# A change to a kernel

A Trainium2 kernel in raw Bass. Each change is traced through the code before it is run; then its result is given, and at the end why.

## The inputs

From the reference program:

~~~python
D_MODEL = 1024
BATCH = 1
SEQ = 256
DEPTH = 2
GRID_W = 64
CTX_LEN = 256
EPS = 1e-6
A_HEADS = 4
A_HEAD_DIM = 128
A_WIDTH = A_HEADS * A_HEAD_DIM
SHORT_CONV_W = 5
DELTA_CHUNK = 64
B_Q_HEADS = 8
B_KV_HEADS = 2
B_HEAD_DIM = 64
B_GROUP = B_Q_HEADS // B_KV_HEADS
B_WIDTH = B_Q_HEADS * B_HEAD_DIM
B_KV_WIDTH = B_KV_HEADS * B_HEAD_DIM
ROPE_AXIS_PAIRS = B_HEAD_DIM // 4
ROPE_THETA = 10000.0
Q_BLOCK = 128
OFF_Z_A = 3 * A_WIDTH
OFF_BA_A = OFF_Z_A + A_WIDTH
OFF_Q_B = OFF_BA_A + 4 * A_HEADS
OFF_K_B = OFF_Q_B + B_WIDTH
OFF_V_B = OFF_K_B + B_KV_WIDTH
HYB_IN_WIDTH = OFF_V_B + B_KV_WIDTH
MIX_WIDTH = A_WIDTH + B_WIDTH
CONF_WIDTH = D_MODEL
CONF_KERNEL = 31
FFN_HIDDEN = ((8 * D_MODEL + 3 * 256 - 1) // (3 * 256)) * 256
N_EVEN = (DEPTH + 1) // 2
N_ODD = DEPTH // 2
F32 = jnp.float32
DEPTH_2 = 1
CHUNK = 64
S5_WIDTH = 512
S5_GROUP = 16
S5_GROUPS = S5_WIDTH // S5_GROUP
S5_STATE = 64
CONV_WIDTH = 512
CONV_K = 3
ATTN_HEADS = 8
HEAD_DIM = 64
N_BRANCH = 3
def setup_inputs(seed=0):
    out = dict(first_inputs(seed))
    for name, value in second_inputs(seed + 1).items():
        if name != "x":
            out[name + "_2"] = value
    return out
def setup_inputs(seed=0):
    import zlib
    import numpy as np
    out = dict(_drawn_inputs(seed))
    spreads = {}
    factors = {'hyb_out_norm': 9.218,
     'hyb_q_norm': 8.0,
     'hyb_k_norm': 8.0,
     'conf_b_in': 6.629,
     'conf_dw_b': 4.382,
     'conf_ln_b': 7.177,
     'conf_b_out': 4.943,
     'b_gate_2': 8.0,
     's5_a_re_2': 64.0,
     's5_a_im_2': 34.496,
     's5_log_dt_2': 37.712,
     's5_b_re_2': 46.912,
     's5_b_im_2': 48.6,
     's5_c_re_2': 48.84,
     's5_c_im_2': 48.08}
    for name, (base, spread) in spreads.items():
        noise = np.random.default_rng([zlib.crc32(name.encode()), seed]).standard_normal(out[name].shape)
        drawn = base * np.exp(spread * noise) if base else spread * noise
        out[name] = __import__('jax').numpy.asarray(drawn.astype(out[name].dtype))
    for name, factor in factors.items():
        out[name] = (out[name] * factor).astype(out[name].dtype)
    return out
~~~

## The kernel

This version passes the check below. Parts that the changes do not touch are left out, as marked.

~~~python
from contextlib import ExitStack
import itertools
import numpy as np
import concourse.bass as bass
from concourse import mybir
F32 = mybir.dt.float32
F32R = mybir.dt.float32r
ALU = mybir.AluOpType
ACT = mybir.ActivationFunctionType
AXX = mybir.AxisListType.X
P = 128
D = 1024
T = 256
KT = D // P
TT = T // P
# ... lines 16 to 19 left out
AH, AHD = 8, 64
# ... lines 21 to 25 left out
HYB_T = 1296
HYB_TC = HYB_T // 4
CTX_T = 272
# ... lines 29 to 83 left out
def constants():
# ... lines 85 to 104 left out
    for name, v in (("cos", np.cos(ang)), ("sin", np.sin(ang) * sign)):
        out[name] = v.reshape(TT, P, AHD).transpose(1, 0, 2).reshape(P, -1)
    out["tvec"] = np.broadcast_to(np.concatenate([np.arange(16), 16 * np.arange(16)]), (P, 32))
    return np.concatenate([np.asarray(out[n], np.float32) for n, _ in CONSTS], 1)
# ... lines 109 to 128 left out
USE = {}
def take_y(name):
    before = BANKS.n[4:7]
    USE[name] = BANKS.take(7), before
# ... lines 133 to 136 left out
def beside(n):
    return [BANKS.take(next(_beside)) for _ in range(n)]
USE["hyb_f"] = [None] * 12
for _name, _c in HYB_CHUNKS:
    if _name == "hyb_t":
        USE["hyb_t", _c] = [BANKS.take(next(_hyb)) for _ in HYB_TILES[_c]]
    else:
        for _b in HYB_BLOCKS[_c]:
            USE["hyb_f"][_b] = BANKS.take(next(_hyb))
# ... lines 146 to 155 left out
NATT = AH * TT
USE["att_s"] = BANKS.turn(NATT, (0, 1))
USE["att_t"] = BANKS.turn(NATT, (2,))
USE["att_o"] = BANKS.turn(AH // 2, (3,))
for _l in ("p5", "q5", "p6", "q6"):
    USE[_l] = beside(2)
# ... lines 162 to 200 left out
USE["fa_s"] = BANKS.turn(NATT, (4, 5))
USE["fa_t"] = BANKS.turn(NATT, (7,))
# ... lines 203 to 211 left out
FFNS = {"ffn0": (3, 0, 0), "ffn1": (3, 3 * NF, NF - 1), "ff": (2, 6 * NF, 2 * NF - 2)}
DONE = []
CHUNKS_OF = {_name: _chunks for _name, _chunks, _ in STREAM}
CHUNKS_OF["mod1"] = NMOD
_used = 0
for _name, _j in ORDERED:
    _chunks = CHUNKS_OF[_name]
    if _name in FFNS:
        _parts, _before, _ = FFNS[_name]
# ... lines 221 to 242 left out
        DONE.append((_u[0], _u[1] + 1, 1))
BLOCKS3 = [(_name, _b) for _name, _n in (("in_a", 12), ("in_v", 4), ("in_b", 12), ("in_g", 24)) for _b in range(_n)]
# ... lines 245 to 250 stand in the diff
    ctx = ExitStack()
    w = {**w, "mod1": w_mod1}
    with ctx:
        def sb(name, n, dt=F32):
            return ctx.enter_context(nc.sbuf_tensor(name, [P, n], dt))
        def sb_both(name, n):
            with nc.sbuf_tensor(name, [P, n], F32) as plain:
                pass
# ... lines 259 to 289 left out
        yT_t = sb("yT", KT * T)
        yT = view(yT_t, 0, KT, T)
# ... lines 292 to 307 left out
        def bank(use):
            b = use[0] if isinstance(use, tuple) else use
            return psum[:, 512 * b:512 * b + 512]
# ... lines 311 to 341 left out
        ptok = view(tok_t, 0, TT, HYB_T - 512)
        pctx = view(tok_t, TT * (HYB_T - 512), TT, CTX_T)
# ... lines 344 to 346 left out
        att_pT = view(ring, 1536, 2, 4, T)
        att_p = view(ring, 3584, 3, 512)
        qbT = view(ring, 5120, 4, T)
        kbT = tok_t[:, 0:512]
        att_r, att_ss = stat(24), stat(24)
        att_max, att_sum = stat(NATT), stat(NATT)
        att_inv = stat(NATT)
# ... lines 354 to 360 left out
        blk_c, blk_v, blk_p = (view(arena, 14432, 32, BLK) for _ in range(3))
# ... lines 362 to 426 left out
        att_rs, att_mx, att_norm, att_half = sem("att_rs"), sem("att_mx"), sem("att_norm"), sem("att_half")
# ... lines 428 to 489 left out
        def wait_free(pe, use):
            if use[1]:
                pe.wait_ge(bank_free[use[0]], use[1])
        def wait_full(eng, use):
            eng.wait_ge(bank_full[use[0]], use[1] + 1)
        def wait_read(eng, use):
            eng.wait_ge(bank_free[use[0]], use[1] + 1)
        def filled(ins, use):
            ins.then_inc(bank_full[use[0]], 1)
        def freed(ins, use):
            ins.then_inc(bank_free[use[0]], 1)
        @block.sync
        def _(sp):
# ... lines 503 to 515 left out
            for name, n, _ in STREAM[3:]:
                c0 = FIRST[name]
                head = min(n, SLOTS)
                for j in range(head):
                    if name == "ffn0" and j == 0:
                        wait_read(sp, USE["att_o"][-1])
# ... lines 522 to 538 left out
        def _(pe):
            mm = nc.tensor.matmul
            def wait_ring(c, i=0):
                pe.wait_ge(ring_ready[SLOT_OF[c]], 16 * (TURN_OF[c] + 1) + 16 * i)
            def transposes(use, parts):
                wait_free(pe, use)
                for n, part in enumerate(parts):
                    last = nc.tensor.transpose(bank(use)[:, n * P:(n + 1) * P], part, ident)
                filled(last, use)
# ... lines 548 to 595 left out
            def out_rows(c0, lhs, p, wait=None, bias=False):
# ... lines 597 to 628 left out
            def ffn(name, n, p):
# ... lines 630 to 671 left out
                def block_out(j, i=0, stop=False):
# ... lines 673 to 675 left out
                    for t in range(TT):
                        hi, lo = (x[:, j % 2, t * P:(t + 1) * P] for x in (h_hi, h_lo))
                        for act_part, w_part in ((hi, w_hi), (hi, w_lo), (lo, w_hi)):
                            for half in range(2):
                                last = mm(Y[:, t, half * 512:half * 512 + 512], act_part,
# ... lines 681 to 685 left out
                    if stop:
                        filled(last, USE["y", p][0])
# ... lines 688 to 711 left out
            def hyb_tokens(c):
                wait_ring(CHUNK["hyb_t", c])
                wt = slot(CHUNK["hyb_t", c])
                for tile, use in zip(HYB_TILES[c], USE["hyb_t", c]):
                    wait_free(pe, use)
                    for k in range(KT):
                        if c == 3 and k % 2 == 0:
                            wait_read(pe, USE["norm1" if tile < TT else "norm0"][k // 2])
                        last = mm(bank(use)[:, 0:HYB_TC], aT[:, k, tile * P:(tile + 1) * P],
                                  wt[:, k * HYB_TC:(k + 1) * HYB_TC], start=(k == 0), stop=(k == KT - 1))
                    filled(last, use)
            def hyb_features(c, blocks):
                wait_ring(CHUNK["hyb_f", c])
                for b in blocks:
# ... lines 726 to 728 left out
                    filled(feature_block(use, slot(CHUNK["hyb_f", c])[:, (b % 3) * D:(b % 3 + 1) * D],
                                         lambda k: aT[:, k, 0:width]), use)
            def decay_logs(n):
# ... lines 732 to 734 left out
                mm(bank(use).rearrange("p (a b) -> p a b", a=NH), ident, bc_out(const(("neg_f", "neg_b")[d]), NH),
                   start=True, stop=False)
                for hh in range(NH):
                    at = 4 * d + hh
                    last = mm(bank(use)[:, hh * P:(hh + 1) * P], g[:, st, at:at + 1].to_broadcast([P, P]),
                              const(("le", "ge")[d]), start=False, stop=(hh == NH - 1))
                filled(last, use)
            def per_head(use, lhs, rhs, start=True, stop=True):
                for hh in range(NH):
                    last = mm(bank(use)[:, hh * P:(hh + 1) * P], lhs(hh), rhs(hh), start=True, stop=True)
# ... lines 745 to 754 left out
            for n, (name, d) in enumerate((("le", 0), ("ge", 1), ("gt", 0), ("lt", 1))):
                mm(bank(use)[:, 16 * n:16 * n + 16], const(name), g[:, :, 4 * d:4 * d + 4], start=True, stop=True)
            filled(mm(bank(use)[:, 64:96], ones, g_t, start=True, stop=True), use)
# ... lines 758 to 776 left out
            for st in range(4):
# ... lines 778 to 780 left out
                filled(per_head(use, kk, kk), use)
# ... lines 782 to 795 left out
            for t in range(TT):
                use = USE["kq"][t]
                wait_free(pe, use)
                filled(per_head(use, lambda hh: feat(kT[:, 0], t, hh), lambda hh: feat(qT, t, hh)), use)
# ... lines 800 to 805 left out
            def mods():
                for m in range(MOD_CTX, NMODS):
                    if m == NMOD:
                        yield
                        pe.wait_ge(mod_taken, 1)
# ... lines 811 to 846 stand in the diff
                wait_free(pe, use)
                x, xt = inverse_of(d)
                for m in range(16):
                    for src, dst in PAIRS[d]:
                        last = mm(bank(use)[rows_of_block(dst), BLK * m:BLK * (m + 1)],
# ... lines 852 to 858 stand in the diff
                wait_free(pe, use)
                x, xt = inverse_of(d)
                for m in range(16):
                    p = blk_p[:, 16 * d + m, :]
                    for src, dst in PAIRS[d]:
                        mm(bank(use)[rows_of_block(src), BLK * m:BLK * (m + 1)], p[rows_of_block(dst)],
                           xt[rows_of_block(dst), m, :], start=True, stop=True)
                    src, dst = PAIRS[d][d]
# ... lines 867 to 873 stand in the diff
            halves = (slice(0, 64), slice(64, 128))
            for half, use in enumerate(USE["p6"]):
                wait_free(pe, use)
                for m in range(8 * half, 8 * half + 8):
                    for d in range(2):
# ... lines 879 to 885 stand in the diff
                wait_free(pe, use)
                for m in range(8 * half, 8 * half + 8):
                    for d in range(2):
# ... lines 889 to 895 stand in the diff
                for d in range(2):
                    st = ORDER[d][s]
                    if s:
                        wait_read(pe, USE["ds", s - 1, d])
                        use = USE["ks", s, d]
                        wait_free(pe, use)
# ... lines 902 to 908 stand in the diff
                    use = USE["vn", s, d]
                    wait_free(pe, use)
                    filled(per_head(use, hs(XT, n), hs(r_st, d)), use)
                if s >= 2:
                    for d in range(2):
                        st = ORDER[d][s]
                        use = USE["os", s, d]
# ... lines 916 to 922 stand in the diff
                        pe.wait_ge(ktail_ready, 2 * s + d + 1)
                        use = USE["ds", s, d]
                        wait_free(pe, use)
                        filled(per_head(use, hs(kt_st, d), hs(vn_st, d)), use)
                if s >= 2:
                    for d in range(2):
                        wait_read(pe, USE["vn", s, d])
# ... lines 930 to 936 stand in the diff
            for t in range(TT):
                transposes(USE["y_t"][t], [ymix[:, t, hh * P:(hh + 1) * P] for hh in range(NH)])
            row_bc(0)
            pe.wait_ge(mod_taken, 2)
            for use in USE["y_t"] + USE["att_o"]:
                wait_read(pe, use)
            out_rows(FIRST["hyb_o"], yT, 0)
# ... lines 944 to 948 left out
            for c in range(8):
# ... lines 950 to 953 left out
                filled(feature_block(use, slot(c0 + c)[:, D:2 * D], lambda k: aT[:, k, 0:T], T), use)
            for n, c in enumerate(CONV_PE):
# ... lines 956 to 959 left out
                for k in range(CONF_K):
                    at = P * (k % 16)
                    last = mm(bank(use)[:, 0:T], tap_diags[n % 2][k // 16][:, at:at + P], cu[:, c, k:k + T],
                              start=(k == 0), stop=(k == CONF_K - 1))
                filled(last, use)
            for use in USE["conv31"]:
                wait_read(pe, use)
            for n, src in enumerate((cc, csq)):
# ... lines 968 to 970 left out
                for i, k in enumerate(order):
# ... lines 972 to 975 left out
                    last = mm(bank(use)[:, 0:T], ones, src[:, k, :], start=(i == 0), stop=(i == KT - 1))
                filled(last, use)
# ... lines 978 to 984 left out
            def projections():
                for name, b in BLOCKS3:
# ... lines 987 to 991 left out
                    if name == "in_v":
                        t = b % 2
                        for k in range(KT):
                            last = mm(bank(use)[:, 0:V2C], aT[:, k, t * P:(t + 1) * P],
                                      slot(c)[:, k * V2C:(k + 1) * V2C], start=(k == 0), stop=(k == KT - 1))
                        filled(last, use)
                    else:
                        filled(feature_block(use, slot(c)[:, (b % 3) * D:(b % 3 + 1) * D], lambda k: aT[:, k, 0:T],
                                             fresh=(5,) if (name, b) == ("in_a", 0) else ()), use)
                    yield
            filler = projections()
            for _ in range(4):
                next(filler)
# ... lines 1005 to 1009 left out
            def cum_k(n):
# ... lines 1011 to 1013 left out
                filled(mm(bank(use), ones, cdiag[:, n % 2, :], start=True, stop=True), use)
            def s5_in(i):
# ... lines 1016 to 1018 left out
                for part in range(2):
                    last = mm(bank(use)[:, part * T:(part + 1) * T], bT[r0:r0 + 32, part, blk, :],
                              uT[r0:r0 + 32, blk, :], start=True, stop=True)
                filled(last, use)
# ... lines 1023 to 1026 left out
            for i in range(S5T):
                next(filler)
                if i + 1 < S5T:
                    s5_in(i + 1)
                for _ in range(BESIDE[i] - 1):
                    next(filler)
# ... lines 1033 to 1037 left out
                for part in range(2):
                    last = mm(bank(use)[r0:r0 + 32, 0:T], c_bd[:, part, i, :], s_ri[:, i % 2, part, :],
                              start=(part == 0), stop=(part == 1))
                if i % 4 == 3:
                    filled(last, use)
                else:
                    last.then_inc(s5_part, 1)
                if i == 13:
# ... lines 1046 to 1048 left out
                    mm(bank(use)[:, 0:8], const("le"), logf[:, 0, :], start=True, stop=True)
                    mm(bank(use)[:, 8:16], ones, logf[:, 0, :], start=True, stop=False)
                    filled(mm(bank(use)[:, 8:16], const("le"), logf[:, 1, :], start=False, stop=True), use)
# ... lines 1052 to 1054 left out
                if i % 4 == 3:
                    next(filler)
# ... lines 1057 to 1059 left out
                    filled(mm(bank(use)[:, 0:T], glu[:, blk, :], y_a[:, blk, :], start=True, stop=True), use)
# ... lines 1061 to 1064 left out
            for n in range(NATT + 4):
                if n < NATT:
                    a, t = n // 2, n % 2
                    q0 = 64 * (a % 2)
                    use = USE["fa_s"][n]
                    wait_free(pe, use)
                    filled(mm(bank(use)[:, 0:(t + 1) * P], q2T[q0:q0 + 64, a // 2, t * P:(t + 1) * P],
                              k2T[q0:q0 + 64, a // 2, 0:(t + 1) * P], start=True, stop=True), use)
                    next(filler, None)
                if 2 <= n < NATT + 2:
# ... lines 1075 to 1077 left out
                if n >= 4 and n % 2 == 1:
# ... lines 1079 to 1083 left out
                    q0 = 64 * (a % 2)
# ... lines 1085 to 1118 left out
        def _(act):
# ... lines 1120 to 1129 left out
            def norm_stats(i):
                src = ybuf if i == 0 else h
                for t in range(TT):
# ... lines 1133 to 1139 left out
                    fn(nrm[:, t, :], src[:, t, :], ACT.Square, accum_out=nss[:, at:at + 1]).then_inc(norm_ss, 1)
                    act.wait_ge(norm_ss, at + 1)
                    fn(nsd[:, at:at + 1], nss[:, at:at + 1], ACT.Sqrt, scale=1.0 / D, bias=epsb[:, :]).then_inc(norm_sd, 1)
                    if t == 0 and i in (2, 4, 6):
                        row_copy(i - 1)
            def norm_evac(i, kps=(1, 3)):
                if i in (2, 4, 6):
                    for kp in (1, 3):
                        use = USE[f"norm{i}"][kp]
                        wait_full(act, use)
                        for j in range(2):
                            k = 2 * kp + j
                            last = fn(yT[:, k, :], bank(use)[:, j * T:(j + 1) * T], ACT.Identity,
                                      scale=ngain[:, i, k:k + 1], bias=nshift[:, i, k:k + 1])
                        freed(last, use)
                        wait_read(act, use)
                        fn(x_hi[:, 2 * kp:2 * kp + 2, :], yT[:, 2 * kp:2 * kp + 2, :], ACT.Copy).then_inc(x_rounded, 1)
                    return
                at = T if i == 0 else 0
                for kp in kps:
                    use = USE[f"norm{i}"][kp]
                    wait_full(act, use)
                    for j in range(2):
                        k = 2 * kp + j
                        last = fn(aT[:, k, at:at + T], bank(use)[:, j * T:(j + 1) * T], ACT.Identity,
                                  scale=ngain[:, i, k:k + 1], bias=nshift[:, i, k:k + 1])
# ... lines 1166 to 1172 left out
            def post_stats(p):
                use = USE["y", p][0]
                fn(act_tick[:, :], epsb[:, :], ACT.Sqrt)
                for t in range(TT):
# ... lines 1177 to 1181 left out
                    fn(nrm[:, t, 0:512], Y[:, t, 0:512], ACT.Square, accum_out=pss[:, 2 * at:2 * at + 1]).then_inc(post_ss, 1)
# ... lines 1183 to 1185 left out
                    fn(nrm[:, t, 512:D], Y[:, t, 512:D], ACT.Square,
                       accum_out=pss[:, 2 * at + 1:2 * at + 2]).then_inc(post_ss, 1)
                    act.wait_ge(post_ss, 2 * at + 2)
                    ch.sync()
                    fn(psd[:, at:at + 1], pss[:, 2 * at + 1:2 * at + 2], ACT.Sqrt, scale=1.0 / D,
                       bias=psm[:, at:at + 1]).then_inc(post_sd, 1)
            def split(name, j, todo, i=0):
                (parts, _, used), c = FFNS[name], CHUNK[name, j]
                uses = USE[name + "_up"] if parts == 3 else USE[name]
                for part in todo:
# ... lines 1196 to 1202 left out
                    fn(w_hi[j % 2][:, at], slot(c)[:, at], ACT.Copy).then_inc(split_hi, 1)
# ... lines 1204 to 1232 left out
            def tokens_evac(c):
                for tile, use in zip(HYB_TILES[c], USE["hyb_t", c]):
                    wait_full(act, use)
                    if tile >= TT:
                        freed(fn(pctx[:, tile - TT, :], bank(use)[:, HYB_TC - CTX_T:HYB_TC], ACT.Copy), use)
# ... lines 1238 to 1240 left out
                    if part:
                        last = fn(zgate[:, tile, at:at + part], bank(use)[:, 0:part], ACT.Copy)
                    if part < HYB_TC:
                        last = fn(ptok[:, tile, at + part - 512:at - 512 + HYB_TC], bank(use)[:, part:HYB_TC], ACT.Copy)
                    freed(last, use)
            def features_evac(blocks):
                for b in blocks:
# ... lines 1248 to 1250 left out
                    freed(fn(cin[:, b, 0:n, 2:T + 2], bank(use)[:, 0:n * T].rearrange("p (s t) -> p s t", s=n), ACT.Copy), use)
# ... lines 1252 to 1256 left out
            def decays(n):
# ... lines 1258 to 1261 left out
                for hh in range(NH):
                    last = fn(dst[:, hh * P:(hh + 1) * P], bank(use)[:, hh * P:(hh + 1) * P], ACT.Exp,
                              bias=ngc[:, st, 4 * d + hh:4 * d + hh + 1])
                freed(last, use)
            def to_tokens(ns):
                for n in ns:
# ... lines 1268 to 1270 left out
                    freed(fn(ktok[:, n, :] if n < 4 else qtok[:, n - 4, :], bank(use), ACT.Copy), use)
            def to_features(ns):
                for n in ns:
# ... lines 1274 to 1276 left out
                    freed(fn(dst, bank(use).rearrange("p (a b) -> p a b", a=NH), ACT.Copy), use)
            def mod_copies():
                for m in range(MOD_CTX, NMODS):
                    if m == NMOD:
                        yield
                    act.wait_ge(ring_used, m + 1)
                    fn(mod_ev(m), mod_acc, ACT.Copy).then_inc(mod_rows, 1)
                    yield
# ... lines 1285 to 1290 left out
            ch(fn(g_a, g_a, ACT.Exp, scale=-1.0))
            ch.mark(fn(na8, row("a_log"), ACT.Exp))
            ch.sync()
            fn(g_a, g_a, ACT.Ln, bias=1.0).then_inc(sp_ready, 1)
# ... lines 1295 to 1299 left out
            for n, (dst, d) in enumerate(((eg, 0), (eg, 1), (etail, 0), (etail, 1))):
                fn(dst[:, :, 4 * d:4 * d + 4], bank(use)[:, 16 * n:16 * n + 16].rearrange("p (s e) -> p s e", s=4), ACT.Exp)
            freed(fn(etot, bank(use)[:, 64:96].rearrange("p (s e) -> p s e", s=4), ACT.Exp), use)
# ... lines 1303 to 1333 left out
            for n in range(4):
                use = USE["to_tok"][6 + n]
                wait_full(act, use)
                freed(fn(vtok[:, n, :], bank(use), ACT.Copy), use)
            act.wait_ge(ut_ready, 4)
            for b in range(4):
                fn(blk_c[rows_of_block(b), 0:16, :], U_of[0][rows_of_block(b), :, rows_of_block(b)], ACT.Copy).then_inc(blocks_copied, 1)
            for n, use in enumerate(USE["att_qk"]):
                wait_full(act, use)
                if n < 2:
# ... lines 1344 to 1381 stand in the diff
            freed(fn(blk_p[:, 0:16, :].rearrange("p a b -> p (a b)"), bank(use), ACT.Copy), use)
            act.wait_ge(zeroed, 1)
            for d in range(2):
                x, xt = inverse_of(d)
                for j in range(2):
# ... lines 1387 to 1409 stand in the diff
            fn(ro_ss, ro_ss, ACT.Sqrt).then_inc(ro_sd, 1)
            for t, use in enumerate(USE["y_t"]):
                wait_full(act, use)
                freed(fn(yT[:, 0:4, t * P:(t + 1) * P], bank(use).rearrange("p (a b) -> p a b", a=NH), ACT.Copy), use)
# ... lines 1414 to 1428 left out
            for c in range(8):
# ... lines 1430 to 1433 left out
                fn(csig[:, c % 2, :], bank(use)[:, T:2 * T], ACT.Sigmoid,
                   bias=col("conf_b_in")[:, 8 + c:9 + c]).then_inc(csig_ready, 1)
            for c, use in zip(CONV_PE, USE["conv31"]):
                wait_full(act, use)
                freed(fn(cc[:, c, :], bank(use)[:, 0:T], ACT.Identity, bias=col("conf_dw_b")[:, c:c + 1]), use)
# ... lines 1439 to 1443 left out
            for k in range(KT):
                act.wait_ge(csq_ready, k + 1)
                fn(cout[:, k, :], csq[:, k, :], ACT.Silu, scale=col("conf_ln_g")[:, k:k + 1],
                   bias=col("conf_ln_b")[:, k:k + 1]).then_inc(conf_out, 1)
            fn(dt, col("log_dt"), ACT.Exp).then_inc(s5_mag, 1)
            act.wait_ge(s5_par, 1)
            fn(mag, s5_a, ACT.Exp).then_inc(s5_mag, 1)
            act.wait_ge(half_ready, 1)
            act.wait_ge(s5_arg, 1)
            fn(sin_h, phi, ACT.Sin, scale=PI).then_inc(s5_trig, 1)
            fn(cos_h, s5_b, ACT.Sin, scale=-PI, bias=halfpi[:, :]).then_inc(s5_trig, 1)
            act.wait_ge(s5_arg, 2)
            fn(trig_tmp[:, 2, :], trig_tmp[:, 0, :], ACT.Sin, scale=PI).then_inc(s5_trig, 1)
            fn(trig_tmp[:, 3, :], trig_tmp[:, 1, :], ACT.Sin, scale=-PI, bias=halfpi[:, :]).then_inc(s5_trig, 1)
# ... lines 1458 to 1467 left out
            def projections():
                for name, b in BLOCKS3:
                    use = USE[name][b]
                    wait_full(act, use)
                    if name == "in_a":
                        last = fn((uT, q2T, k2T)[b // 4][:, b % 4, :], bank(use)[:, 0:T], ACT.Copy)
                    elif name == "in_v":
                        c, t = b // 2, b % 2
                        last = fn(v2[:, t, c * V2C:(c + 1) * V2C], bank(use)[:, 0:V2C], ACT.Copy)
                    elif name == "in_b":
                        last = fn(cin2[:, b, 2:T + 2], bank(use)[:, 0:T], ACT.Copy)
                    else:
                        last = fn(gT[:, b, :], bank(use)[:, 0:T], ACT.Identity, bias=col("b_gate_2")[:, b:b + 1])
                    freed(last, use)
                    yield
            filler = projections()
            for _ in range(4):
                next(filler)
            for n, use in enumerate(USE["b_bar"]):
                wait_full(act, use)
                freed(fn(bT[:, n, :, :].rearrange("p a b -> p (a b)"), bank(use), ACT.Copy), use)
            for i in range(S5T):
                for _ in range(BESIDE[i]):
                    next(filler)
                if i % 4 == 3:
                    next(filler)
# ... lines 1494 to 1499 left out
                if i == 11:
                    act.wait_ge(logf_in, 1)
                    ch(fn(lf_a, lf_a, ACT.Exp, scale=-1.0))
                    fn(lf_a, lf_a, ACT.Ln, bias=1.0).then_inc(logf_sp, 1)
            for n in range(NATT + 5):
                if n < NATT:
                    next(filler, None)
# ... lines 1507 to 1511 left out
                    fn(fa_p[:, n % 3, 0:width], fa_p[:, n % 3, 0:width], ACT.Exp, bias=fa_max[:, n:n + 1],
                       accum_out=fa_sum[:, n:n + 1]).then_inc(fa_exp, 1)
                if 2 <= n < NATT + 2:
# ... lines 1515 to 1523 left out
                    freed(fn(fa_pT[:, a % 2, 0:t + 1, t * P:(t + 1) * P],
                             bank(use)[:, 0:(t + 1) * P].rearrange("p (a b) -> p a b", a=t + 1), ACT.Copy), use)
                if n >= 8 and (n - 8) % 4 == 0:
# ... lines 1527 to 1529 left out
                    freed(fn(y_c[:, m, :], bank(use)[:, 0:T], ACT.Copy), use)
            for _ in filler:
                pass
# ... lines 1533 to 1544 left out
        def _(dve):
# ... lines 1546 to 1598 left out
            def norm_evac(i, kps=(0, 2)):
                if i in (2, 4, 6):
                    pair = lambda x, kp: x[:, 2 * kp:2 * kp + 2, :]
                    for kp in (0, 2):
# ... lines 1603 to 1610 left out
                        v.tensor_copy(pair(x_hi, kp), pair(yT, kp)).then_inc(x_own, 1)
                    for kp in range(4):
                        dve.wait_ge(x_rounded if kp % 2 else x_own, i - 2 + kp // 2 + 1)
                        tt(pair(x_lo, kp), pair(yT, kp), pair(x_hi, kp).bitcast(F32), ALU.subtract).then_inc(x_split, 1)
# ... lines 1615 to 1729 left out
            ch.mark(v.reduce_sum(att_ss[:, 0:20], att_sq[:, 0:1280].rearrange("p (a b) -> p a b", b=AHD), axis=AXX))
            ch.mark(v.reduce_sum(att_ss[:, 20:24], att_sq[:, 1280:1536].rearrange("p (a b) -> p a b", b=AHD), axis=AXX))
            ch.sync()
            mean_eps(att_ss, att_ss, AHD).then_inc(att_ms, 1)
# ... lines 1734 to 1748 left out
            def unit_rows(n0, n1, scale):
# ... lines 1750 to 1757 left out
                if scale:
                    ch(ts(kq_r[:, part], kq_r[:, part], scale, None, ALU.mult))
# ... lines 1760 to 1796 left out
            def att_scale(n):
                wait_read(dve, USE["att_s"][n])
                ch(v.reciprocal(att_inv[:, n:n + 1], att_sum[:, n:n + 1]))
                ts(att_p[:, n % 3, :], att_p[:, n % 3, :], att_inv[:, n:n + 1], None, ALU.mult).then_inc(att_norm, 1)
            def att_rows(n):
                if n < NATT:
                    use = USE["att_s"][n]
                    wait_full(dve, use)
                    ch(v.reduce_max(att_max[:, n:n + 1], bank(use), axis=AXX))
# ... lines 1806 to 1811 stand in the diff
                    for t, use in enumerate(USE["kq"]):
                        wait_full(dve, use)
# ... lines 1814 to 1826 stand in the diff
            dve.wait_ge(zeroed, 1)
            grid = bank(use).rearrange("p (a b) -> p a b", b=BLK)
# ... lines 1829 to 1842 stand in the diff
                    st = ORDER[d][s]
                    if s == 0:
                        v.tensor_copy(r_st[:, d, :], vtok[:, st, :]).then_inc(resid_ready, 1)
                        continue
                    use = USE["ks", s, d]
                    wait_full(dve, use)
# ... lines 1849 to 1854 stand in the diff
                    wait_full(dve, use)
                    freed(tt(quad(vn_st[:, d, :]), quad(bank(use)), bc_in(beta[:, st, 4 * d:4 * d + 4], P), ALU.mult), use)
                if s >= 2:
                    for d in range(2):
                        st = ORDER[d][s]
                        use = USE["os", s, d]
# ... lines 1861 to 1866 stand in the diff
                        ch.mark(tt(quad(S[:, d, :]), quad(S[:, d, :]), bc_in(etot[:, st, 4 * d:4 * d + 4], P), ALU.mult))
                if s < 3:
# ... lines 1869 to 1879 left out
                if s >= 2:
                    for d in range(2):
# ... lines 1882 to 1884 left out
                            ch(tt(o_sum[:, st, :], o_sum[:, st, :], tmp_st[:, d, :], ALU.add))
                        use = USE["oi", s, d]
# ... lines 1887 to 1892 stand in the diff
            dve.wait_ge(ro_sd, 1)
            ch(v.reciprocal(ro_r, ro_ss))
# ... lines 1895 to 1919 left out
            ahead = iter(range(2, KT))
# ... lines 1921 to 2108 left out
            for n in range(NATT):
# ... lines 2110 to 2115 left out
                bias = ck1[:, a, :] if t else ck0[:, a, :]
# ... lines 2117 to 2162 left out
        def _(pool):
# ... lines 2164 to 2373 left out
~~~

## The check

Each version is built for the chip and then run in the instruction-level simulator with its race detector on. The run must end, and the outputs must be finite and agree with the reference within bounds. A version can fail by a data race, a semaphore race, a deadlock, NaN or inf, wrong values, a read of memory that it has not written, or a refusal by the build. The simulator fills memory that was never written with NaN and refuses most reads of bytes that still belong to an earlier tile.

## Change 1, to the kernel above

~~~diff
--- before.py
+++ after.py
@@ -245,6 +245,7 @@
 BESIDE = [2 if _i % 2 else 1 for _i in range(S5T)]
 ORDER = ((2, 3, 0, 1), (3, 2, 1, 0))
 MOD_AT = [(2 * _n, 2) if _n < 3 * MOD_CTX else (3 * MOD_CTX + _n, 1) for _n in range(3 * NMODS)]
+ATT_IN = (2, 2, 2, 2, 1, 1, 1, 1, 1, 1, 1, 1, 1, 1, 1)
 PAIRS = (((0, 1), (2, 3)), ((1, 0), (3, 2)))
 BLK = 32
 def build(nc, w, w_mod1, cols_in, rows_in, consts_in, b_out_in, c_bd_in, glu_in, b_in, x_in, ctx_in, out):
@@ -811,36 +812,43 @@
                     mod_products(m)
                     yield
                     mod_columns(m)
-            between = mods()
-            for n in range(NATT + 4):
-                if n < NATT:
-                    a, t = n // 2, n % 2
-                    q0 = 64 * (a % 2)
-                    use = USE["att_s"][n]
-                    wait_free(pe, use)
-                    filled(mm(bank(use), qbT[q0:q0 + 64, a // 2, t * P:(t + 1) * P], kbT[q0:q0 + 64, :],
-                              start=True, stop=True), use)
-                if 2 <= n < NATT + 2:
-                    m = n - 2
-                    pe.wait_ge(att_norm, m + 1)
-                    transposes(USE["att_t"][m], [att_p[:, m % 3, kb * P:(kb + 1) * P] for kb in range(4)])
-                if n >= 4 and n % 2 == 1:
-                    a = (n - 4) // 2
-                    wait_read(pe, USE["att_t"][2 * a + 1])
-                    use = USE["att_o"][a // 2]
-                    if a % 2 == 0:
+            def attention():
+                for n in range(NATT + 4):
+                    if n < NATT:
+                        a, t = n // 2, n % 2
+                        q0 = 64 * (a % 2)
+                        use = USE["att_s"][n]
                         wait_free(pe, use)
-                    q0 = 64 * (a % 2)
-                    for kb in range(4):
-                        v = pctx[:, kb, 128 + q0:192 + q0] if kb < 2 else ptok[:, kb - 2, 640 + q0:704 + q0]
-                        last = mm(bank(use)[q0:q0 + 64, 0:T], v, att_pT[:, a % 2, kb, :],
-                                  start=(kb == 0), stop=(kb == 3))
-                    if a % 2:
-                        filled(last, use)
-                    else:
-                        last.then_inc(att_half, 1)
-                if n % 2 == 1:
-                    next(between)
+                        filled(mm(bank(use), qbT[q0:q0 + 64, a // 2, t * P:(t + 1) * P], kbT[q0:q0 + 64, :],
+                                  start=True, stop=True), use)
+                    if 2 <= n < NATT + 2:
+                        m = n - 2
+                        pe.wait_ge(att_norm, m + 1)
+                        transposes(USE["att_t"][m], [att_p[:, m % 3, kb * P:(kb + 1) * P] for kb in range(4)])
+                    if n >= 4 and n % 2 == 1:
+                        a = (n - 4) // 2
+                        wait_read(pe, USE["att_t"][2 * a + 1])
+                        use = USE["att_o"][a // 2]
+                        if a % 2 == 0:
+                            wait_free(pe, use)
+                        q0 = 64 * (a % 2)
+                        for kb in range(4):
+                            v = pctx[:, kb, 128 + q0:192 + q0] if kb < 2 else ptok[:, kb - 2, 640 + q0:704 + q0]
+                            last = mm(bank(use)[q0:q0 + 64, 0:T], v, att_pT[:, a % 2, kb, :],
+                                      start=(kb == 0), stop=(kb == 3))
+                        if a % 2:
+                            filled(last, use)
+                        else:
+                            last.then_inc(att_half, 1)
+                    yield
+            def pause():
+                for _ in range(next(steps, 0)):
+                    next(between, None)
+                    next(units, None)
+                next(between, None)
+            between, units, steps = mods(), attention(), iter(ATT_IN)
+            for _ in range(10):
+                next(between)
             pe.wait_ge(blocks_inverse, 1)
             for d in range(2):
                 use = USE["p5"][d]
@@ -852,7 +860,7 @@
                                   U_of[d][rows_of_block(src), m, rows_of_block(dst)], x[rows_of_block(src), m, :],
                                   start=True, stop=True)
                 filled(last, use)
-            next(between)
+            pause()
             for d in range(2):
                 wait_read(pe, USE["p5"][d])
                 use = USE["q5"][d]
@@ -867,7 +875,7 @@
                     last = mm(bank(use)[rows_of_block(dst), BLK * m:BLK * (m + 1)], xt[rows_of_block(dst), m, :],
                               p[rows_of_block(dst)], start=True, stop=True)
                 filled(last, use)
-            next(between)
+            pause()
             for use in USE["q5"]:
                 wait_read(pe, use)
             pe.wait_ge(x2_copied, 1)
@@ -879,7 +887,7 @@
                         last = mm(bank(use)[halves[1 - d], 64 * (m % 8):64 * (m % 8 + 1)], U_of[d][halves[d], m, halves[1 - d]],
                                   X2[halves[d], m, :], start=True, stop=True)
                 filled(last, use)
-            next(between)
+            pause()
             pe.wait_ge(xt_copied, 1)
             for half, use in enumerate(USE["q6"]):
                 wait_read(pe, USE["p6"][half])
@@ -889,7 +897,7 @@
                         last = mm(bank(use)[halves[d], 64 * (m % 8):64 * (m % 8 + 1)], blk_p2[halves[1 - d], m, :],
                                   XT_m[halves[1 - d], 16 * d + m, halves[1 - d]], start=True, stop=True)
                 filled(last, use)
-            next(between)
+            pause()
             for use in USE["q6"]:
                 wait_read(pe, use)
             for s in range(4):
@@ -902,7 +910,7 @@
                         filled(per_head(use, lambda hh: feat(kT[:, st // 2], st, hh),
                                         lambda hh: S[:, d, hh * P:(hh + 1) * P]), use)
                 if s:
-                    next(between)
+                    pause()
                 for d in range(2):
                     n = 4 * d + ORDER[d][s]
                     pe.wait_ge(resid_ready, 2 * s + d + 1)
@@ -916,7 +924,7 @@
                         wait_free(pe, use)
                         filled(per_head(use, lambda hh: feat(qT, st, hh),
                                         lambda hh: S[:, d, hh * P:(hh + 1) * P]), use)
-                next(between)
+                pause()
                 if s < 3:
                     for d in range(2):
                         wait_read(pe, USE["vn", s, d])
@@ -930,7 +938,9 @@
                         use = USE["oi", s, d]
                         wait_free(pe, use)
                         filled(per_head(use, hs(intraT, 2 * d + ORDER[d][s]), hs(vn_st, d)), use)
-                next(between)
+                pause()
+            for _ in units:
+                pass
             for _ in between:
                 pass
             pe.wait_ge(y_mixed, 2)
@@ -1344,38 +1354,45 @@
                     freed(fn(qbT[:, :, n * P:(n + 1) * P], bank(use).rearrange("p (a b) -> p a b", a=4), ACT.Copy), use)
                 else:
                     freed(fn(kbT, bank(use), ACT.Copy), use)
-            between = mod_copies()
-            for n in range(NATT + 4):
-                if n < NATT:
-                    act.wait_ge(att_mx, n + 1)
-                    if n >= 3:
-                        wait_full(act, USE["att_t"][n - 3])
-                    use = USE["att_s"][n]
-                    wait_full(act, use)
-                    freed(fn(att_p[:, n % 3, :], bank(use), ACT.Exp, scale=AHD ** -0.5,
-                             bias=att_max[:, n:n + 1], accum_out=att_sum[:, n:n + 1]), use)
-                if 2 <= n < NATT + 2:
-                    m = n - 2
-                    a, t = m // 2, m % 2
-                    use = USE["att_t"][m]
-                    wait_full(act, use)
-                    if a >= 2:
-                        if a % 2 == 0:
-                            act.wait_ge(att_half, a // 2)
-                        else:
-                            wait_full(act, USE["att_o"][(a - 2) // 2])
-                    freed(fn(att_pT[:, a % 2, :, t * P:(t + 1) * P],
-                             bank(use).rearrange("p (a b) -> p a b", a=4), ACT.Copy), use)
-                if n >= 8 and (n - 8) % 4 == 0:
-                    m = (n - 8) // 4
-                    use = USE["att_o"][m]
-                    wait_full(act, use)
-                    freed(fn(yT[:, 4 + m, :], bank(use)[:, 0:T], ACT.Copy), use)
-                if n % 2 == 1:
-                    next(between)
-            use = USE["att_o"][3]
-            wait_full(act, use)
-            freed(fn(yT[:, 7, :], bank(use)[:, 0:T], ACT.Copy), use)
+            def attention():
+                for n in range(NATT + 4):
+                    if n < NATT:
+                        act.wait_ge(att_mx, n + 1)
+                        if n >= 3:
+                            wait_full(act, USE["att_t"][n - 3])
+                        use = USE["att_s"][n]
+                        wait_full(act, use)
+                        freed(fn(att_p[:, n % 3, :], bank(use), ACT.Exp, scale=AHD ** -0.5,
+                                 bias=att_max[:, n:n + 1], accum_out=att_sum[:, n:n + 1]), use)
+                    if 2 <= n < NATT + 2:
+                        m = n - 2
+                        a, t = m // 2, m % 2
+                        use = USE["att_t"][m]
+                        wait_full(act, use)
+                        if a >= 2:
+                            if a % 2 == 0:
+                                act.wait_ge(att_half, a // 2)
+                            else:
+                                wait_full(act, USE["att_o"][(a - 2) // 2])
+                        freed(fn(att_pT[:, a % 2, :, t * P:(t + 1) * P],
+                                 bank(use).rearrange("p (a b) -> p a b", a=4), ACT.Copy), use)
+                    if n >= 8 and (n - 8) % 4 == 0:
+                        m = (n - 8) // 4
+                        use = USE["att_o"][m]
+                        wait_full(act, use)
+                        freed(fn(yT[:, 4 + m, :], bank(use)[:, 0:T], ACT.Copy), use)
+                    yield
+                use = USE["att_o"][3]
+                wait_full(act, use)
+                freed(fn(yT[:, 7, :], bank(use)[:, 0:T], ACT.Copy), use)
+            def pause():
+                for _ in range(next(steps, 0)):
+                    next(between, None)
+                    next(units, None)
+                next(between, None)
+            between, units, steps = mod_copies(), attention(), iter(ATT_IN)
+            for _ in range(10):
+                next(between)
             act.wait_ge(blocks_inverse, 1)
             use = USE["p5"][0]
             wait_full(act, use)
@@ -1387,23 +1404,27 @@
                     b = 2 * d + j
                     last = fn(X2[rows_of_block(b), :, rows_of_block(j)], x[rows_of_block(b)], ACT.Copy)
             last.then_inc(x2_copied, 1)
-            next(between)
+            pause()
             use = USE["q5"][0]
             wait_full(act, use)
             grid = bank(use).rearrange("p (a b) -> p a b", b=BLK)
             for src, dst in PAIRS[0]:
                 fn(XT_m[rows_of_block(src), 0:16, rows_of_block(dst)], grid[rows_of_block(src)], ACT.Copy, scale=-1.0)
             freed(fn(X2[rows_of_block(1), :, rows_of_block(0)], grid[rows_of_block(1)], ACT.Copy, scale=-1.0), use)
-            next(between)
+            pause()
             use = USE["p6"][0]
             wait_full(act, use)
             freed(fn(blk_p2[:, 0:8, :].rearrange("p a b -> p (a b)"), bank(use), ACT.Copy), use)
-            next(between)
+            pause()
             use = USE["q6"][0]
             wait_full(act, use)
             grid = bank(use).rearrange("p (a b) -> p a b", b=64)
             fn(XT_m[0:64, 0:8, 64:128], grid[0:64], ACT.Copy, scale=-1.0)
             freed(fn(XT_m[64:128, 16:24, 0:64], grid[64:128], ACT.Copy, scale=-1.0), use)
+            for _ in range(len(ATT_IN) - 3):
+                pause()
+            for _ in units:
+                pass
             for _ in between:
                 pass
             act.wait_ge(ro_ms, 1)
@@ -1806,6 +1827,14 @@
                     ts(att_max[:, n:n + 1], att_max[:, n:n + 1], -(AHD ** -0.5), None, ALU.mult).then_inc(att_mx, 1)
                 if n:
                     att_scale(n - 1)
+            def attention():
+                for n in range(NATT + 1):
+                    att_rows(n)
+                    yield
+            def pause():
+                for _ in range(next(steps, 0)):
+                    next(units, None)
+            units, steps = attention(), iter(ATT_IN)
             for k in range(BLK - 1):
                 eliminate(k)
                 if k == 5:
@@ -1814,13 +1843,12 @@
                         for d in range(2):
                             last = tt(intraT[:, 2 * d + t, :], bank(use), decay[:, 2 * d + t, :], ALU.mult)
                         freed(last, use)
-                if 6 <= k < 6 + NATT + 1:
-                    att_rows(k - 6)
             ch(v.transpose(blk_o1.rearrange("p m j -> p j m"), blk_v.rearrange("p i j -> p j i")))
             v.transpose(blk_o2.rearrange("p m i -> p i m"), blk_v.rearrange("p i j -> p i j")).then_inc(blocks_inverse, 1)
             use = USE["p5"][1]
             wait_full(dve, use)
             freed(v.tensor_copy(blk_p[:, 16:32, :].rearrange("p a b -> p (a b)"), bank(use)), use)
+            pause()
             mod_take(0)
             use = USE["q5"][1]
             wait_full(dve, use)
@@ -1829,14 +1857,17 @@
             for src, dst in PAIRS[1]:
                 ts(XT_m[rows_of_block(src), 16:32, rows_of_block(dst)], grid[rows_of_block(src)], -1.0, None, ALU.mult)
             freed(ts(X2[rows_of_block(2), :, rows_of_block(1)], grid[rows_of_block(2)], -1.0, None, ALU.mult), use)
+            pause()
             use = USE["p6"][1]
             wait_full(dve, use)
             freed(v.tensor_copy(blk_p2[:, 8:16, :].rearrange("p a b -> p (a b)"), bank(use)), use)
+            pause()
             use = USE["q6"][1]
             wait_full(dve, use)
             grid = bank(use).rearrange("p (a b) -> p a b", b=64)
             ts(XT_m[0:64, 8:16, 64:128], grid[0:64], -1.0, None, ALU.mult)
             freed(ts(XT_m[64:128, 24:32, 0:64], grid[64:128], -1.0, None, ALU.mult), use)
+            pause()
             wait_read(dve, USE["gates"])
             for s in range(4):
                 for d in range(2):
@@ -1849,6 +1880,8 @@
                     freed(tt(quad(tmp_st[:, d, :]), quad(bank(use)), bc_in(eg[:, st, 4 * d:4 * d + 4], P), ALU.mult), use)
                     wait_read(dve, use)
                     tt(r_st[:, d, :], vtok[:, st, :], tmp_st[:, d, :], ALU.subtract).then_inc(resid_ready, 1)
+                if s:
+                    pause()
                 for d in range(2):
                     st = ORDER[d][s]
                     use = USE["vn", s, d]
@@ -1861,6 +1894,7 @@
                         wait_full(dve, use)
                         dst = o_sum[:, st, :] if s == 2 else tmp_st[:, d, :]
                         freed(tt(quad(dst), quad(bank(use)), bc_in(eg[:, st, 4 * d:4 * d + 4], P), ALU.mult), use)
+                pause()
                 if 0 < s < 3:
                     for d in range(2):
                         st = ORDER[d][s]
@@ -1887,6 +1921,9 @@
                         wait_full(dve, use)
                         freed(tt(o_sum[:, st, :], o_sum[:, st, :], bank(use), ALU.add), use)
                         wait_read(dve, use)
+                pause()
+            for _ in units:
+                pass
             ch(tt(r_st, o_sum, o_sum, ALU.mult))
             ch(v.reduce_sum(ro_ss, r_st.rearrange("p t (a b) -> p (t a) b", a=NH), axis=AXX))
             mean_eps(ro_ss, ro_ss, HD).then_inc(ro_ms, 1)
~~~

### Trace

1. Hunks in order.
 - `ATT_IN`: fifteen entries, four 2s and eleven 1s, sum 19.
 - PE: the context-attention loop becomes generator `attention()`. Ten `next(between)` run at once, and `pause()` replaces single `next(between)` calls. Touches att_s banks 0 and 1, att_t bank 2, att_o bank 3, `att_norm`, `att_half`, and through `mods()` `mod_taken`.
 - ACT: the same split, with `att_mx`, `att_p`, `att_pT`, `yT[4:8]` and `mod_copies()`.
 - DVE: `att_rows` leaves the `eliminate` loop and goes into pauses around p5, q5, p6, q6 and the state loop. `mod_take(0)` now follows the first pause.

2. Are the pause counts equal? PE has four in the block inverse, two for s=0 and three for each of s=1, 2, 3, so 4+2+9 = 15. DVE has four, then 2+9, so 15. ACT has three printed plus `len(ATT_IN) - 3` = 12, so 15. Units: 19 nexts run n=0..18 on PE and ACT, and `for _ in units` runs n=19 (and ACT's tail copy of att_o[3]). DVE has 17 units, finished early; `next(units, None)` tolerates the rest. Counts agree.

3. Does the attention stay consistent taken alone?
 - PE unit n needs `att_norm` n-1, which is DVE unit n-1, and banks freed by ACT units n-1 and n-2.
 - DVE unit n needs att_s[n] filled by PE unit n, and att_s[n-1] freed by ACT unit n-1.
 - ACT unit n needs `att_mx` n+1 from DVE unit n, and att_t[n-2] from PE unit n.
 - First trips: PE 0, DVE 0, ACT 0, PE 1, and so on. Middle: ACT n=8 copies att_o[0], filled by PE n=7; PE n=9 then finds bank 3 free. Last: PE n=19 fills att_o[3], and ACT's tail reads it.
 
 No cycle inside the units.

4. Do the units cycle with the block inverse? PE issues q5 after units 0 and 1; p5 was evacuated by ACT and DVE before their own first pause. PE unit 3 needs DVE unit 2, which stands behind DVE's q5[1] evacuation, and PE issued q5 before its second pause. The same pattern holds for p6 and q6. These orders close.

5. Does the third generator, `mods()`, fit inside a pause? PE runs
 `for m in range(MOD_CTX, NMODS): if m == NMOD: yield; pe.wait_ge(mod_taken, 1)`, then `mod_products(m)`, `yield`, `mod_columns(m)`.
 Let K = NMOD - MOD_CTX. Nexts 1..K issue products for m = MOD_CTX..NMOD-1. Next K+1 issues the last columns and yields at m == NMOD. Next K+2 issues the wait on `mod_taken`. On DVE, `mod_take(0)` is the first take printed here, and presumably raises `mod_taken` to 1; its body is left out.

6. What does the passing version say about K? It runs `next(between)` once for each odd n of 0..19, ten times, before p5, and its DVE reaches `mod_take(0)` after evacuating p5[1]. If K+2 were at most 10, PE would wait on `mod_taken` before issuing p5, and DVE would wait on p5: a hang. So K is at least 9. From the other side, `mod_take(0)` stands before DVE's q5[1] evacuation and PE's p6 waits for q5 to be read, so PE can issue only nexts 11 (after p5) and 12 (after q5) before it. If `mod_take(0)` needs all K+1 nexts, K is at most 11. K is 9, 10 or 11.

7. Which one? The feature blocks of `hyb_features` show three 128-column blocks of 1024 per chunk, and `MOD_AT` gives three entries per m. Six vectors of 1024 per layer are 48 blocks, so 16 chunks. Shift and scale for the context are 16 blocks, needing six chunks. That gives K = 10, an inference since `NMOD` and `MOD_CTX` are left out. It also matches the old placement: next 11 finishes the columns just before `mod_take(0)`.

8. Run the new first pause on PE with K = 10. `pause()` does, for ATT_IN[0] = 2: `next(between)`, `next(units)`, `next(between)`, `next(units)`, then one more `next(between)`.
 - Next 11: columns of the last chunk, yield.
 - Unit 0: fills att_s[0].
 - Next 12: `pe.wait_ge(mod_taken, 1)`.
 - Unit 1, which fills att_s[1], stands behind that wait.
 
 DVE's first pause runs `att_rows(0)` and then `att_rows(1)`. The second does `wait_full(dve, USE["att_s"][1])`. Only after it comes `mod_take(0)`. PE therefore waits for DVE's take, and DVE waits for PE's unit 1. The Trainium skill's overview says each engine has its own instruction stream and synchronizes only through semaphores, so PE's later matmul cannot be reached past its own wait.

9. The other values: with K = 9 the wait is next 11, before unit 0; DVE stops in `att_rows(0)`, the same cycle. With K = 11 the wait is next 13, after unit 1; DVE passes units 0 and 1 (`att_scale(0)` needs ACT unit 0, whose inputs are there), takes, and PE continues. Two of three values hang, the likelier one among them.

10. Could ACT break the cycle? Its next 11 is the idle yield, unit 0 frees att_s[0], and next 12 waits for `ring_used` of a chunk that PE has not yet multiplied. ACT raises neither att_s[1] full nor, on the printed lines, `mod_taken`. It joins the stall.

11. Remaining places: whether recurrence buffers or the `beside` banks overlap attention's rests on left-out lines. `x2_copied`, `xt_copied` and the ring wait on `att_o[-1]` keep their printed forms.

12. Weighing: the cycle between `mod_taken` and att_s is fixed by program order, so it would strike on every schedule if K is 9 or 10. Data faults are only possibilities in unseen allocations. The forecast is a deadlock in the first pause, with the unseen chunk counts as the residual doubt.

Verdict before the run: it deadlocks (chance of passing: 14 in 100).

### Result

The version deadlocked.

~~~text
DeadlockException: Deadlock detected!
simulate(): machine quiescent with 13 timeline(s) still parked — deadlock:
  Core 0: DVE waits for PE, PE waits for DVE.
  The program has branches, so an instruction said to be still to come may never run.
  Core 0: DVE is stuck at I-6098 (TensorReduce, kernel.py:1826): bank_full1 (Sem106) is 8 and must be >= 9. PE I-1158 (Matmult, kernel.py:822) would add 1, but comes 9 instructions after I-1148, where PE is stuck; 46 more instructions would add to it.
  Core 0: PE is stuck at I-1148 (EventSemaphore, just before kernel.py:568): mod_taken (Sem131) is 0 and must be >= 1. DVE I-6109 (Memset, kernel.py:1585) would add 1, but comes 6 instructions after I-6098, where DVE is stuck; 1 m
~~~

## Trying a fix

Step 8 found it: `bank_full1`, 8 where DVE's `reduce_max` needs 9, is unit 1's `att_s`; `mod_taken`, 0 where PE needs 1, is the second `next(between)`. The message's end is cut. `mod_take(0)` must precede DVE's first `pause()`, which needs unit 1.

~~~diff
--- before.py
+++ after.py
@@ -1849,6 +1849,6 @@
             wait_full(dve, use)
             freed(v.tensor_copy(blk_p[:, 16:32, :].rearrange("p a b -> p (a b)"), bank(use)), use)
+            mod_take(0)
             pause()
-            mod_take(0)
             use = USE["q5"][1]
             wait_full(dve, use)
~~~

PE's next 11 precedes unit 0 and likely supplies all that `mod_take(0)` needs; the take then releases next 12, and unit 1 follows. This restores the take's old place directly after p5's evacuation, and the pause counts stay at fifteen. The remaining risk is a fault hidden until now: left-out bank turns or buffers of the state loop may assume that attention has already ended. Chance of passing: 69 in 100.

The patched version passed the check.

The pass confirms that taking before the pause breaks the cycle, and that the forecast's hidden fault, a guess at left-out bank turns and buffers, does not show in the simulator; the patched version was not run on a chip. The patch cures the fault and keeps the change's interleaving; on DVE, units 0 and 1 now come after the take. The body of `mod_take` is left out; the pass shows that the take raises `mod_taken` without anything that PE issues behind its wait on it. The take had to move only because PE keeps its order: by the printed code, running PE's unit 1 before its next 12 would open the ring too, but that was not run. The printed code shows no second place to mend.

## Why change 1 failed

An in-order engine cannot reach an instruction behind its own unmet wait, so waits and increments on two or more engines must not close a ring; program order decides this. In the kernel before the change, PE issued all attention before p5 and DVE's `att_rows` calls came before `mod_take(0)`, so no attention wait stood between p5's evacuation and the take. The Trainium skill's overview says that engines synchronize only through semaphores, so a chip would likely hang as well (not run).

The trace in hindsight. The forecast of a deadlock in the first pause was right, and step 8 decided it. Step 7 reached K = 10 by inference, since `NMOD` and `MOD_CTX` are left out, and steps 5 and 6 leaned on the unprinted body of `mod_take`. The message settles the doubt of step 9: the stall is on bank 1, so DVE had passed `att_rows(0)`, which is the K = 10 case. K = 9 would have stopped on bank 0, and K = 11 would not have stopped here. The patched version's pass also answers step 11's open question about overlapping buffers, as far as the simulator checks it.

To carry over. When work is interleaved through generators on several engines, write out the order of waits and increments of every generator in each pause, and of the code around the pause, on each engine, including a semaphore wait hidden inside a generator that the change does not edit.
